# A change to a kernel

A Trainium2 kernel in raw Bass. Each change is traced through the code before it is run; then its result is given, and at the end why.

## The inputs

From the reference program:

~~~python
D_MODEL = 1024
BATCH = 1
SEQ = 256
DEPTH = 1
CHUNK = 64
Q_BLOCK = 128
SSM_WIDTH = D_MODEL // 2
SSM_GROUP = 16
SSM_GROUPS = SSM_WIDTH // SSM_GROUP
SSM_STATE = 64
ATT_HEADS = 4
ATT_SUB_DIM = 64
ATT_V_DIM = 2 * ATT_SUB_DIM
ATT_QK_WIDTH = ATT_HEADS * 2 * ATT_SUB_DIM
ATT_V_WIDTH = ATT_HEADS * ATT_V_DIM
IN_WIDTH = SSM_WIDTH + 2 * ATT_QK_WIDTH + ATT_V_WIDTH + 2 * D_MODEL
N_EXPERTS = 32
TOP_K = 4
D_EXPERT = D_MODEL
SWIGLU_ALPHA = 1.702
SWIGLU_LIMIT = 7.0
MOE_BLOCK = 256
RMS_EPS = 1e-6
kernel_name = "hybrid_s5_diffattn_moe_block"
~~~

The reference program's inputs, by name, type and shape:

~~~text
x: float32 [1, 256, 1024]
norm1_g: float32 [1, 1024]
w_in: float32 [1, 1024, 4096]
b_gate: float32 [1, 2048]
ssm_a_re: float32 [1, 32, 64]
ssm_a_im: float32 [1, 32, 64]
ssm_log_dt: float32 [1, 32]
ssm_b_re: float32 [1, 32, 64, 16]
ssm_b_im: float32 [1, 32, 64, 16]
ssm_c_re: float32 [1, 32, 16, 64]
ssm_c_im: float32 [1, 32, 16, 64]
ssm_d: float32 [1, 512]
ssm_w_glu: float32 [1, 512, 512]
ssm_b_glu: float32 [1, 512]
q_norm_g: float32 [1, 64]
k_norm_g: float32 [1, 64]
lambda_q1: float32 [1, 64]
lambda_k1: float32 [1, 64]
lambda_q2: float32 [1, 64]
lambda_k2: float32 [1, 64]
subln_g: float32 [1, 128]
w_proj_ssm: float32 [1, 512, 1024]
w_proj_att: float32 [1, 512, 1024]
w_out: float32 [1, 1024, 1024]
norm2_g: float32 [1, 1024]
w_router: float32 [1, 1024, 32]
b_router: float32 [1, 32]
w_up: float32 [1, 32, 1024, 2048]
b_up: float32 [1, 32, 2048]
w_down: float32 [1, 32, 1024, 1024]
b_down: float32 [1, 32, 1024]
~~~

## The kernel

This version passes the check below. Parts that the changes do not touch are left out, as marked.

~~~python
import math
from contextlib import ExitStack
import concourse.bass as bass
from concourse import mybir
ALU = mybir.AluOpType
ACT = mybir.ActivationFunctionType
F32 = mybir.dt.float32
I32 = mybir.dt.int32
U32 = mybir.dt.uint32
AX = mybir.AxisListType.X
P = 128
D = 1024
TOK = 256
TT = TOK // P
KT = D // P
G, PS, H = 32, 64, 16
GG = G // 2
S = G * H
# ... lines 19 to 24 left out
E, TOPK = 32, 4
SLOTS = 64
EXTRA = TOK * TOPK // (SLOTS + 1)
# ... lines 28 to 39 left out
SEMS = """diag scale_ps consts a_in c_in b_in vec_in d_in lam_in dve_step pool_step x_sq x_var x_rs xn xT_ps xT dt aT_in
# ... lines 41 to 45 left out
 sig act aT2_ps aT2 ysb summed up_used dn_used bup_used dsel fin fin_out wr_in loop_z u_turn
 ahead_in up_tail dn_tail wg gated first_rows row_left row_right cT g1_in gate_ps out_ps rank routed o_read row_used up_half dn_half fin_right first_in dt_in""".split()
def mixer_and_experts(nc, a, out):
    ctx = ExitStack()
    with ctx:
# ... lines 51 to 65 left out
        UT, DT = KT // 2, KT // 4
# ... lines 67 to 72 left out
        dn_w = [[at(kb, 4, D) for kb in (64, 80)], [at(kb, 4, D) for kb in (176, 120)]]
# ... lines 74 to 91 left out
        hx = at(96, TT, D)
# ... lines 93 to 97 left out
        xnT = at(112, KT, TOK)
        xT = at(84, KT, TOK)
# ... lines 100 to 114 left out
        mixT = at(144, KT, TOK)
# ... lines 116 to 147 left out
        g1 = sm(0, KT)
# ... lines 149 to 170 left out
        g2 = sm(458, KT)
        g2_rows = sm(466, KT)
# ... lines 173 to 179 left out
        hT = at(152, KT, P)
# ... lines 181 to 186 left out
        xg = at(192, KT, SLOTS)
# ... lines 188 to 192 left out
        actT_last = at(144, 4, 2, SLOTS)
        y_s = at(142, 4 * P)
        selw = at(146, TT, P)
        swT = at(147, TT, P)
        swT_last = at(148, TT, P)
        selg = at(197.5, TT, SLOTS)
        R1 = at(192, TT * E)
        wr = at(193, KT, LC)
# ... lines 201 to 212 left out
        before = at(204.5, E)
# ... lines 214 to 221 left out
        B = [ctx.enter_context(nc.psum_tensor(f"bank{i}", [P, 512], F32)) for i in range(8)]
# ... lines 223 to 228 left out
        dn_in = [[ctx.enter_context(nc.semaphore(f"dn{i}_in_{parity}")) for i in range(DT)]
                 for parity in ("even", "odd")]
# ... lines 231 to 234 left out
        def halves(i):
            return slot_of(i).rearrange("p a b -> p (a b)").rearrange("p (k n) -> p k n", k=4)
        def piece(i):
            slot = slot_of(i)
            if i == 0:
                w = a["w_in"][0].rearrange("(k p) n -> p k n", p=P)
                return [(halves(0)[:, 2:4], w[:, 2:4, 0:512])]
            if i < 8:
                w = a["w_in"][0].rearrange("(k p) n -> p k n", p=P)
                return [(halves(i), w[:, 4 * (i % 2):4 * (i % 2) + 4, 512 * (i // 2):512 * (i // 2) + 512])]
# ... lines 245 to 263 left out
            return [(halves(i), w[:, 4 * (c % 2):4 * (c % 2) + 4, 512 * (c // 2):512 * (c // 2) + 512])]
        def first_pairs():
            w = a["w_in"][0].rearrange("(k p) n -> p k n", p=P)
            return [(halves(0)[:, 0:2], w[:, 0:2, 0:512])]
# ... lines 268 to 275 left out
        def _(sp):
            def load_up_tile(b, e, parity, j):
                sp.dma_start(up_w[parity][j],
                             w_up[bass.ds(e, 1), 2 * P * j:2 * P * (j + 1), :]
                             .rearrange("o (p r) (h n) -> p (o r) h n", r=2, h=2)).then_inc(up_in[parity][j], 16)
            def load_dn(b, e, parity, j):
                sp.dma_start(dn_w[parity][j],
                             w_dn[bass.ds(e, 1), 4 * P * j:4 * P * (j + 1), :]
                             .rearrange("o (p r) n -> p (o r) n", p=P)).then_inc(dn_in[parity][j], 16)
            sp.dma_start(hx[:, 0, :], a["x"][0, 0:P, :]).then_inc(x_in[0], 16)
# ... lines 286 to 289 left out
            sp.dma_start(hx[:, 1, :], a["x"][0, P:2 * P, :]).then_inc(x_in[1], 16)
# ... lines 291 to 300 left out
            for i in (*range(21), PIECES - 1, *range(21, PIECES - 1)):
# ... lines 302 to 312 left out
                elif i >= RING:
# ... lines 314 to 318 left out
                elif i == 0:
# ... lines 320 to 379 left out
            def load_up(b, e, parity, order=ORDER):
                for k in range(SHARED):
                    sp.wait_ge(s["up_used"], UT * b - UT + order.index(k) + 1)
                    load_up_tile(b, e, parity, k)
            def load_ahead(b, e, parity):
                sp.wait_ge(s["up_used"], UT * b - UT)
                for k in range(SHARED, UT):
                    load_up_tile(b, e, parity, k)
            def load_downs(b, e, parity):
                for j in range(DT):
                    sp.wait_ge(s["dn_used"], DT * b - 2 * DT + j + 1)
                    load_dn(b, e, parity, j)
# ... lines 392 to 397 left out
            for nth, j in enumerate(ORDER_0[1:]):
                sp.wait_ge(s["up_used"], nth + 2)
# ... lines 400 to 428 left out
                    load_downs(4, 4, 0)
            load_up(5, 5, 1)
            load_ahead(6, 6, 0)
            load_downs(6, 6, 0)
            sp.wait_ge(s["table_in"], 16)
            fourth_last = sp.value_load(table_row[0:1, 2:3], min_val=E - 4, max_val=E + EXTRA - 3)
            last_b = fourth_last + 3
            with sp.Fori(6, TURN, 2) as b:
                this, after, later = expert_of(b), expert_of(b + 1), expert_of(b + 2)
                after_up = expert_of(b + 1)
                load_up(b, this, 0)
                load_ahead(b + 1, after, 1)
                load_downs(b + 1, after, 1)
                load_up(b + 1, after_up, 1)
                load_ahead(b + 2, later, 0)
                load_downs(b + 2, later, 0)
            load_up(TURN, expert_of(TURN), 0)
            load_ahead(TURN + 1, expert_of(TURN + 1), 1)
            with sp.Fori(TURN + 1, last_b, 2) as b:
                this, after, later = expert_of(b), expert_of(b + 1), expert_of(b + 2)
                after_up = expert_of(b + 1)
                load_up(b, this, 1)
                load_downs(b, this, 1)
                load_ahead(b + 1, after, 0)
                load_up(b + 1, after_up, 0)
                load_downs(b + 1, after, 0)
                load_ahead(b + 2, later, 1)
            last = expert_of(last_b)
            sp.wait_ge(s["up_used"], UT * last_b - UT + ORDER_LAST.index(0) + 1)
            load_up_tile(last_b, last, 1, 0)
            sp.wait_ge(s["up_used"], UT * last_b - UT + ORDER_LAST.index(1) + 1)
            for r, arrived in enumerate((s["up_tail"], up_in[1][1])):
                sp.dma_start(up_w[1][1][:, r], w_up[bass.ds(last, 1), 2 * P:4 * P, :]
                             .rearrange("o (p r) (h n) -> r p (o h) n", r=2, h=2)[r]).then_inc(arrived, 16)
            sp.wait_ge(s["dn_used"], DT * last_b - 2 * DT + 1)
            load_dn(last_b, last, 1, 0)
            sp.wait_ge(s["dn_used"], DT * last_b - 2 * DT + 2)
# ... lines 466 to 474 stand in the diff
            steps = [0]
            def link(ins):
                steps[0] += 1
                ins.then_inc(s["pool_step"], 1)
                pool.wait_ge(s["pool_step"], steps[0])
            pool.memset(warm, 0.0).then_inc(s["consts"], 1)
            pool.wait_ge(s["consts"], 1)
            pool.memset(ones, 1.0).then_inc(s["consts"], 1)
            link(pool.memset(ident, 0.0))
            pool.affine_select(out=ident, in_=ident, compare_op=ALU.not_equal, fill=1.0, base=0,
                               pattern=[[-1, P]], channel_multiplier=1).then_inc(s["consts"], 1)
            pool.memset(ltri, 1.0)
            pool.memset(tq, 0.0)
            link(pool.memset(tk, 0.0))
            link(pool.affine_select(out=ltri, in_=ltri, compare_op=ALU.is_gt, fill=0.0, base=0,
                                    pattern=[[1, P]], channel_multiplier=-1))
            for half in range(2):
                lo = 64 * half
                for row in range(2):
                    q0, k0 = P * row, P * row + CHUNK
                    pool.affine_select(out=tq[lo:lo + 64, q0:q0 + CHUNK], in_=tq[lo:lo + 64, q0:q0 + CHUNK],
                                       compare_op=ALU.not_equal, fill=1.0, base=-row,
                                       pattern=[[0, CHUNK]], channel_multiplier=1)
                    last = pool.affine_select(out=tk[lo:lo + 64, k0:k0 + CHUNK],
                                              in_=tk[lo:lo + 64, k0:k0 + CHUNK],
                                              compare_op=ALU.not_equal, fill=-BIG, base=-row,
                                              pattern=[[0, CHUNK]], channel_multiplier=1)
                link(last)
            pool.iota(iota, pattern=[[1, 5 * SLOTS]], base=1, channel_multiplier=0,
                      allow_small_or_imprecise_dtypes=True)
            link(pool.iota(iop, pattern=[[0, 1]], base=-E, channel_multiplier=1,
                           allow_small_or_imprecise_dtypes=True))
            pool.wait_ge(s["xT"], 4)
            pool.wait_ge(s["x_rs"], 3)
            for t in range(TT):
                for half in range(2):
                    o = (slice(None), slice(4 * half, 4 * half + 4), slice(P * t, P * t + P))
# ... lines 512 to 525 left out
            for t, lo in ((0, 64), (1, 0)):
                pool.tensor_copy(qz[lo:lo + 64, t], tq[lo:lo + 64].unsqueeze(1).to_broadcast([64, HEADS, TOK]))
                pool.tensor_copy(kz[lo:lo + 64, t], tk[lo:lo + 64].unsqueeze(1).to_broadcast([64, HEADS, TOK]))\
# ... lines 529 to 551 left out
        def _(pe):
# ... lines 553 to 561 left out
            def idle_products(n):
                for _ in range(n):
                    pe.matmul(B[6][:, 0:P], ones, ones, start=True, stop=True, skip_group_check=True)
# ... lines 565 to 568 left out
            pe.transpose(B[7][:, 0:KT], g1_rows[0:KT, :], ident[0:KT, 0:KT]).then_inc(s["xT_ps"], 1)
            def turn_x(t):
                pe.wait_ge(x_in[t], 16)
                for half in range(2):
                    transposes([(B[2 * t + half][:, P * k:P * k + P],
                                 hx[:, t, P * (4 * half + k):P * (4 * half + k) + P]) for k in range(4)])\
                        .then_inc(s["xT_ps"], 1)
            turn_x(0)
            def z_piece(i, tokens, bank, t):
                piece_arrived(i)
                for k in range(4):
                    last = pe.matmul(B[bank][:, :], tokens[:, 4 * (i % 2) + k, P * t:P * t + P],
                                     halves(i)[:, k, :], start=(i % 2 == 0 and k == 0),
# ... lines 582 to 587 left out
            for k in range(4):
                if k == 2:
                    piece_arrived(0)
                pe.matmul(B[0][:, :], xT[:, k, 0:P], halves(0)[:, k, :], start=(k == 0), stop=False)
# ... lines 592 to 613 left out
            def gate_tile(n):
# ... lines 615 to 620 left out
                for k in range(KT):
                    last = pe.matmul(B[n % 2][:, 0:TOK], slot_of(i)[:, k, P * (n % 2):P * (n % 2) + P],
                                     xnT[:, k, :], start=(k == 0), stop=(k == KT - 1))
# ... lines 624 to 677 left out
            def chunk_outputs():
                pe.wait_ge(s["m_in"], 16 * L * 4)
                pe.wait_ge(s["s_prev"], 2)
                for slot in range(4):
                    def o(q):
                        return B[6 + slot // 2][32 * q:32 * q + 32, 256 * (slot % 2):256 * (slot % 2) + 256]
                    for g2 in range(2):
                        for q in range(4):
                            i = 4 * slot + q
                            pe.matmul(o(q)[:, P * g2:P * g2 + P], SS[:, i, g2, :], CC[:, i, g2, H:H + P],
                                      start=True, stop=False, skip_group_check=True, tile_position=(0, 32 * q))
                    for g2 in range(2):
                        for q in range(4):
                            g = 8 * slot + 2 * q + g2
                            last = pe.matmul(o(q)[:, P * g2:P * g2 + P], U[:, g % 8, g // 8, :], MM[:, 8 * q + 2 * slot + g2, :],
                                             start=False, stop=(g2 == 1), skip_group_check=True,
# ... lines 694 to 739 left out
            for h in range(HEADS):
# ... lines 741 to 751 left out
                elif h == 2:
# ... lines 753 to 763 left out
            for n in range(KT):
# ... lines 765 to 778 left out
                elif n % 2 == 1:
                    last.then_inc(s["ps_ssm"], 1)
            pe.wait_ge(s["oT"], 1)
            for n in range(KT):
# ... lines 783 to 790 left out
                elif n % 2 == 1:
                    last.then_inc(s["ps_att"], 1)
            def up_bias(b, banks=(0, 1)):
                pe.wait_ge(bup_in, 64)
                pe.wait_ge(s["bsel"], b + 1)
                for n in banks:
                    for h in range(2):
                        rows = slice(E * (2 * h + n), E * (2 * h + n) + E)
                        last = pe.matmul(B[n][64 * h:64 * h + 64, :], bsel[rows, :], bup[rows, :],
                                         start=True, stop=False, skip_group_check=True)
                if banks[-1] == 1:
                    last.then_inc(s["bup_used"], 1)
            def turn_h(t, half):
# ... lines 804 to 806 left out
                transposes([(B[4 + half][:, P * k:P * k + P],
                             hx[:, t, P * (4 * half + k):P * (4 * half + k) + P]) for k in range(4)])\
                    .then_inc(s["hT_ps"], 1)
            def turn_last(quarter):
                pe.wait_ge(s["h"], 4 + quarter)
                pe.wait_ge(s["hT"], 2)
                transposes([(B[1 if quarter else 5][:, P * k:P * k + P],
                             hx[:, 1, P * (4 + 2 * quarter + k):P * (4 + 2 * quarter + k) + P]) for k in range(2)])\
                    .then_inc(s["hT_ps"], 1)
            def logits(t, half):
                pe.wait_ge(s["wr_g"], 1)
                pe.wait_ge(s["hT"], 2 * t + half + 1)
                for k in range(4 * half, 4 * half + 4):
                    if t == 1 and k == 6:
                        pe.wait_ge(s["hT"], 5)
                    last = pe.matmul(B[6 + t][:, 0:LC], hT[:, k, :], wr[:, k, :],
                                     start=(k == 0), stop=(k == KT - 1))
                if half == 1:
                    last.then_inc(s["lg_ps"], 1)
            def ranks(t):
                o = B[6]
                pe.wait_ge(s["routed"], t + 1)
                if t == 0:
                    pe.matmul(o[:, E:2 * E], ones, R1[:, 0:E], start=True, stop=False, skip_group_check=True)
                    pe.matmul(o[:, 0:E], ltri, R1[:, 0:E], start=False, stop=True, skip_group_check=True)\
                        .then_inc(s["rk_ps"], 1)
                else:
                    pe.matmul(o[:, E:2 * E], ltri, R1[:, E:], start=False, stop=True, skip_group_check=True)\
                        .then_inc(s["rk_ps"], 1)
            def counts():
                for u in range(TT):
                    last = pe.matmul(B[7][:, 0:E], ones, R1[:, E * u:E * u + E], start=(u == 0), stop=(u == 1),
                                     skip_group_check=True)
                last.then_inc(s["rk_ps"], 1)
            for t in range(TT):
                for i in range(21, PIECES):
# ... lines 843 to 846 left out
                    if t == 1 and c >= 2:
                        for half in range(2):
                            for k in range(4):
                                if c == 3 and half == 1 and k == 2:
                                    turn_last(0)
                                last = pe.matmul(B[0 if half else 3][:, 0:256], mixT[:, 4 * (c - 2) + k, P:2 * P],
                                                 halves(i)[:, k, 256 * half:256 * half + 256],
# ... lines 854 to 862 left out
                    for k in range(4):
                        last = pe.matmul(B[2 * t + c // 2][:, :], mixT[:, 4 * (c % 2) + k, P * t:P * t + P],
                                         halves(i)[:, k, :], start=(c % 2 == 0 and k == 0),
# ... lines 866 to 871 left out
                    elif t == 1 and c == 1:
                        logits(0, 0)
                        logits(0, 1)
            def gather_first(t, columns=range(2)):
                pe.wait_ge(s["sel"], t + 1)
                for j in columns:
                    for n in range(2):
                        last = pe.matmul(B[2 + j][64 * n:64 * n + 64, 0:256], selg[:, t, :],
                                         hx[:, t, 512 * n + 256 * j:512 * n + 256 * j + 256],
                                         start=(t == 0), stop=(t == TT - 1), skip_group_check=True)
                    if t == TT - 1:
                        last.then_inc(s["first_rows"], 1)
            def turn_first(j):
                pe.wait_ge(s["row_right"] if j else s["row_left"], 1)
                transposes([(B[2 + j][:, P * r:P * r + P], xrow[:, P * (2 * j + r):P * (2 * j + r) + P])
                            for r in range(2)]).then_inc(s["xg_ps"], 1)
            def dense():
                pe.matmul(B[5][:, 0:256], ident, hx[:, 0, 0:256], start=True, stop=True, skip_group_check=True)
            gather_first(0, (0,))
            turn_last(1)
            logits(1, 1)
            gather_first(0, (1,))
            up_bias(0)
            ranks(1)
            dense()
            def gather(nth):
                pe.wait_ge(s["sel"], nth + 1)
                for t in range(TT):
                    for n in range(2):
                        last = pe.matmul(B[2][64 * n:64 * n + 64, :], selg[:, t, :],
                                         hx[:, t, 512 * n:512 * n + 512], start=(t == 0), stop=(t == TT - 1),
                                         skip_group_check=True)
                last.then_inc(s["xr_ps"], 1)
            def turn_rows(nth):
                pe.wait_ge(s["xrow"], nth - 1)
                transposes([(B[2][:, P * j:P * j + P], xrow[:, P * j:P * j + P]) for j in range(4)])\
                    .then_inc(s["xg_ps"], 1)
            def scatter(tokens=range(TT), turned=swT, opening=False):
                for t in tokens:
                    for n in range(2):
# ... lines 912 to 925 stand in the diff
                transposes([(B[3][:, P * t:P * t + P], selw[:, t, :]) for t in range(TT)])\
                    .then_inc(s["swt_ps"], 1)
            def turn_weights():
                pe.wait_ge(s["gw"], 1)
                transposes([(B[4][0:2 * E, P * t:P * t + P], gw[:, t].rearrange("p n e -> p (n e)")) for t in range(TT)]).then_inc(s["gT_ps"], 1)
            def weighted_biases():
                pe.wait_ge(s["gT"], 1)
                pe.wait_ge(s["bd_in"], 32)
                for t in range(TT):
                    for n in range(2):
                        rows = slice(E * n, E * n + E)
                        pe.matmul(B[4 + 2 * t + n][:, :], gwT[rows, P * t:P * t + P], bdn[rows, :],
                                  start=False, stop=False, skip_group_check=True)
            def residual():
                for t in range(TT):
                    for n in range(2):
# ... lines 942 to 962 stand in the diff
                order = ORDER_0 if first else ORDER_LAST if last_block or next_to_last else ORDER
                for j in order:
                    if first and j == 1:
                        pe.wait_ge(s["xg"], 2)
                    if last_block and j == order[-1]:
                        pass
                    elif j < SHARED:
                        if not (ahead and j == 0):
                            pe.wait_ge(up_in[parity][j], 16 * b + 16)
                    else:
                        if ahead and j == SHARED:
                            pe.wait_ge(s["ahead_in"], 16 * (6 if b == 1 else 11))
                        pe.wait_ge(up_in[parity][j], 8 * b + (8 if parity else 16))
                    by_row = [(r, n) for r in range(2) for n in range(2)]
                    by_bank = [(r, n) for n in range(2) for r in range(2)]
                    rows = [[up_w[parity][j][:, r, q // 2, 512 * (q % 2):512 * (q % 2) + 512] for q in range(4)]
                            for r in range(2)]
                    if ahead and j == 0:
                        rows = [ahead_row, rows[0]]
                    if last_block and j == order[-1]:
                        by_bank = by_row
                        pe.wait_ge(s["up_tail"], 16)
                    for r, n in (by_bank if j == order[-1] else by_row):
                        if last_block and j == order[-1] and (r, n) == (1, 0):
                            pe.wait_ge(up_in[parity][j], 16 * b + 16)
                        for h in range(2):
                            last = pe.matmul(B[n][64 * h:64 * h + 64, :], xg[:, 2 * j + r, :],
                                             rows[r][2 * h + n],
                                             start=False, stop=(j == order[-1] and r == 1),
                                             skip_group_check=True)
                        if first and j == 0 and (r, n) == by_row[1]:
                            last.then_inc(s["row_used"], 1)
                        if j == order[-1] and (r, n) == (1, 0):
                            last.then_inc(s["up_half"], 1)
                    last.then_inc(s["up_used"], 1)
                    if last_block and j == order[1]:
                        pe.wait_ge(s["ysb"], b)
# ... lines 1000 to 1002 left out
                elif not first:
                    pe.wait_ge(s["ysb"], b)
# ... lines 1005 to 1016 left out
                    .then_inc(s["aT2_ps"], 1)
                if last_block:
                    scatter(tokens=(1,))
                if not last_block:
                    pe.wait_ge(s["glu_sb"], 2 * b + 2)
                    if not first:
                        up_bias(b + 1)
                    turn_rows(b + 2)
                pe.wait_ge(s["aT2"], b + 1)
                if last_block:
                    last_products(b, parity)
                for k in range(0 if last_block else KT):
                    if k % 4 == 0:
                        pe.wait_ge(dn_in[parity][k // 4], 8 * b + (8 if parity else 16))
                    for n in range(2):
                        last = pe.matmul(B[3][64 * n:64 * n + 64, :], actT[:, k % 4, k // 4, :],
                                         dn_w[parity][k // 4][:, k % 4, 512 * n:512 * n + 512],
                                         start=(k == 0), stop=(k == KT - 1), skip_group_check=True)
                    if k % 4 == 3:
                        last.then_inc(s["dn_used"], 1)
                if first:
                    up_bias(1)
                    turn_weights()
            gather_first(1)
            counts()
            turn_first(0)
            turn_first(1)
            expert_block(0, 0, first=True)
            pe.wait_ge(s["table_in"], 16)
            fourth_last = pe.value_load(table_row[0:1, 2:3], min_val=E - 4, max_val=E + EXTRA - 3)
            last_b = fourth_last + 3
            expert_block(1, 1, ahead=True, opening=True)
            expert_block(2, 0)
            expert_block(3, 1, ahead=True)
            expert_block(4, 0, biased=True)
            with pe.Fori(5, last_b - 2, 2) as b:
                expert_block(b, 1)
                expert_block(b + 1, 0)
# ... lines 1055 to 1063 stand in the diff
                .then_inc(s["dt_in"], 16)
            act.dma_start(g1_rows[0:KT, :], a["norm1_g"][0].rearrange("(k p) -> k p", p=P)).then_inc(s["g1_in"], 16)
            for src, o in ((a["ssm_a_re"], 0), (a["ssm_a_im"], 1)):
                act.dma_start(natA[0:GG, o, :], src[0].rearrange("(g t) p -> g (t p)", t=2))\
                    .then_inc(s["a_in"], 16)
            act.wait_ge(s["consts"], 1)
            act.activation(warm, warm, ACT.Exp)
            act.wait_ge(s["dt_in"], 16)
            act.activation(dts[0:GG], dts[0:GG], ACT.Exp).then_inc(s["dt"], 1)
            for t in range(TT):
                act.wait_ge(x_in[t], 16)
                act.activation(x_junk[:, t, :], hx[:, t, :], ACT.Square, accum_out=xs[:, t:t + 1])\
                    .then_inc(s["x_sq"], 1)
                act.wait_ge(s["x_var"], t + 1)
                act.activation(xr[:, t:t + 1], xs[:, t:t + 1], ACT.Sqrt).then_inc(s["x_rs"], 1)
            act.wait_ge(s["act_in"], 1)
            act.activation(mg[:, 0, :], pa[:, 2, :], ACT.Exp)
            act.activation(mg[:, 1, :], pa[:, 2, :], ACT.Exp, scale=float(L))
            act.wait_ge(s["scale_ps"], 1)
            act.activation(x_scale, B[7][:, 0:TOK], ACT.Copy).then_inc(s["x_rs"], 1)
            act.activation(tr[:, 3, :], tr[:, 2, :], ACT.Sin)
            act.activation(tr[:, 4, :], tr[:, 1, :], ACT.Sin).then_inc(s["sincos"], 1)
            for t in range(TT):
                act.wait_ge(piece_used, 2)
                act.activation(u_tm[:, t, :], B[t][:, :], ACT.Copy, scale=xr[:, t:t + 1]).then_inc(s["u_sb"], 1)
            act.wait_ge(s["act_in"], 2)
            act.activation(lamv[:, 0:2], lamv[:, 2:4], ACT.Exp).then_inc(s["lam_n"], 1)
            def stack(n, dense, stacked):
                act.wait_ge(s["cp_ready"], n + 1)
                for t in range(2):
                    last = act.activation(stacked[64 * n:64 * n + 64, :, t, :], dense[64 * t:64 * t + 64], ACT.Copy)
                return last
            def norm_squares(n, dst):
                act.wait_ge(piece_used, 4 + 2 * n)
                for t in range(TT):
                    act.activation(dst[:, t, :], B[2 + 2 * n + t][:, :], ACT.Square)\
                        .then_inc(s["q_sq"], 1)
            stack(0, c_re.rearrange("p g e h -> p g (e h)"), CC).then_inc(s["stacked"], 1)
# ... lines 1102 to 1108 left out
            act.activation(uc2.rearrange("p r s h -> p s r h"), uc.rearrange("p s (r h) -> p s r h", h=H),
                           ACT.Copy).then_inc(s["u_turn"], 1)
# ... lines 1111 to 1113 left out
            for t in range(TT):
                act.activation(v_tm[:, t, :], B[6 + t][:, :], ACT.Copy).then_inc(s["v_sb"], 1)
# ... lines 1116 to 1125 left out
            for f in range(8):
                act.wait_ge(s["wT_ps"], f + 1)
                act.activation(WIN_M[:, 2 * f:2 * f + 2].rearrange("p a b c -> p (a b c)"),
                               B[4 + f % 4][:, :], ACT.Copy).then_inc(s["wT_sb"], 1)
            for f in range(2):
                act.wait_ge(s["kk_ps"], f + 1)
                act.activation(KK[:, 2 * f:2 * f + 2].rearrange("p a b c -> p (a b c)"),
                               B[4 + f][:, :], ACT.Copy).then_inc(s["kk_sb"], 1)
            for m in range(2):
                act.wait_ge(s["U_ps"], m + 1)
                act.activation(U[:, 4 * m:4 * m + 4].rearrange("p a b c -> p (a b c)"),
                               B[6 + m][:, :], ACT.Copy).then_inc(s["U_sb"], 1)
            gate(2)
            for m in range(2):
                act.wait_ge(s["st_ps"], m + 1)
                act.activation(S_sb[:, 2 * m:2 * m + 2].rearrange("p a b c -> p (a b c)"),
                               B[6 + m][:, :], ACT.Copy).then_inc(s["st_sb"], 1)
            gate(3)
            def chunk_outputs():
                for m in range(2):
                    act.wait_ge(s["y_ps"], m + 1)
                    for i in range(2):
                        act.activation(Y_sb[:, :, 2 * m + i].rearrange("p t g h -> p g t h"),
                                       B[6 + m][:, 256 * i:256 * i + 256]
                                       .rearrange("p (g t h) -> p g t h", g=2, h=H),
                                       ACT.Copy).then_inc(s["y_sb"], 1)
# ... lines 1152 to 1166 left out
            def turned(u):
# ... lines 1168 to 1171 left out
                act.activation(wTs[:, u % 2, 0:t + 1, :].rearrange("p a b -> p (a b)"),
                               B[2 + u % 2][:, 0:P * (t + 1)], ACT.Copy).then_inc(s["w_sb"], 1)
            def turned_w_glu():
                act.wait_ge(s["y_ps"], 2)
                act.wait_ge(slot_in[16 % RING], 16 * sum(len(piece(j)) for j in range(16 % RING, 17, RING)))
                for q in range(4):
                    last = act.activation(wg[:, q].rearrange("p c (t r) -> p c t r", t=4),
                                          pv(16)[:, q, :].rearrange("p (t c r) -> p c t r", t=4, c=4), ACT.Copy)
# ... lines 1180 to 1199 left out
            for h in range(HEADS):
# ... lines 1201 to 1204 left out
                elif h == 3:
# ... lines 1206 to 1215 left out
                elif h == 2:
# ... lines 1217 to 1221 left out
            def h_square(t, half):
# ... lines 1223 to 1225 left out
                act.activation(h_junk, hx[:, t, 512 * half:512 * half + 512],
                               ACT.Square, accum_out=xs2[:, t, half:half + 1]).then_inc(s["x_sq"], 1)
            def h_turned(t, half):
# ... lines 1229 to 1231 left out
                act.activation(hT[:, 4 * half:4 * half + 4, :],
                               B[4 + half][:, :].rearrange("p (k n) -> p k n", k=4),
                               ACT.Copy).then_inc(s["hT"], 1)
# ... lines 1235 to 1244 left out
            for quarter, total in enumerate((xs2[:, 1, 1:2], xs_right)):
                act.wait_ge(s["h"], 4 + quarter)
                act.wait_ge(s["x_sq"], 5 + quarter)
                act.activation(h_junk[:, 0:256], hx[:, 1, 512 + 256 * quarter:768 + 256 * quarter],
                               ACT.Square, accum_out=total).then_inc(s["x_sq"], 1)
                act.wait_ge(s["hT_ps"], 4 + quarter)
                act.activation(hT[:, 4 + 2 * quarter:6 + 2 * quarter, :],
                               B[1 if quarter else 5][:, 0:256].rearrange("p (k n) -> p k n", k=2),
                               ACT.Copy).then_inc(s["hT"], 1)
            h_scale(1)
            act.wait_ge(s["first_rows"], 1)
            act.activation(xrow.rearrange("q (j r p) -> q j r p", j=2, r=2)[:, 0],
                           B[2][:, 0:256].rearrange("q (p r) -> q r p", r=2), ACT.Copy).then_inc(s["row_left"], 1)
            act.wait_ge(s["top_e"], 1)
            for t in range(TT):
                act.activation(top_w[:, t, 0:TOPK], top_v[:, t, 0:TOPK], ACT.Exp,
                               bias=xs[:, t:t + 1], accum_out=xr[:, t:t + 1]).then_inc(s["top_x"], 1)
            def gathered_rows(nth):
                act.wait_ge(s["xr_ps"], nth - 1)
                act.activation(xrow.rearrange("q (j r p) -> q j r p", j=2, r=2),
                               B[2][:, :].rearrange("q (j p r) -> q j r p", j=2, r=2), ACT.Copy).then_inc(s["xrow"], 1)
            def selection_turned(b, home):
                act.wait_ge(s["swt_ps"], b + 1)
                act.activation(home.rearrange("p a b -> p (a b)"), B[3][:, 0:2 * P], ACT.Copy).then_inc(s["swT"], 1)
            def expert_block(b, last_block=False):
                if last_block:
                    selection_turned(b, swT_last)
                for n in range(2):
                    act.wait_ge(s["glu_sb"], 2 * b + n + 1)
                    act.activation(part(sig_t, n), part(glu_t, n), ACT.Sigmoid, scale=ALPHA).then_inc(s["sig"], 1)
                if not last_block:
                    selection_turned(b, swT)
                    gathered_rows(b + 2)
                act.wait_ge(s["aT2_ps"], b + 1)
                act.activation((actT_last if last_block else actT).rearrange("p a b c -> p (a b c)"), B[3][:, :], ACT.Copy)\
                    .then_inc(s["aT2"], 1)
                for c in range(2 if last_block else 0):
                    if c == 0:
                        act.wait_ge(s["dn_half"], 1)
                    else:
                        act.wait_ge(s["dn_used"], DT * b + 1)
                    act.activation(y_s[:, 256 * c:256 * c + 256], B[3 - c][:, 0:256], ACT.Copy)\
                        .then_inc(s["ysb"], 1)
                if not last_block:
                    act.wait_ge(s["dn_used"], DT * b + DT)
                    act.activation(y_s, B[3][:, :], ACT.Copy).then_inc(s["ysb"], 1)
            act.wait_ge(s["loop_z"], 1)
            expert_block(0)
            act.wait_ge(s["table_in"], 16)
            fourth_last = act.value_load(table_row[0:1, 2:3], min_val=E - 4, max_val=E + EXTRA - 3)
            last_b = fourth_last + 3
# ... lines 1296 to 1307 stand in the diff
            def link(ins):
                steps[0] += 1
                ins.then_inc(s["dve_step"], 1)
                dve.wait_ge(s["dve_step"], steps[0])
            TTo, TS, STT = dve.tensor_tensor, dve.tensor_scalar, dve.scalar_tensor_tensor
            def turned(t, half):
                dve.wait_ge(s["xT_ps"], 2 * t + half + 2)
                TTo(xT[:, 4 * half:4 * half + 4, P * t:P * t + P],
                    B[2 * t + half][:, :].rearrange("p (k n) -> p k n", k=4),
                    g1[:, 4 * half:4 * half + 4].unsqueeze(2).to_broadcast([P, 4, P]), ALU.mult)\
                    .then_inc(s["xT"], 1)
            def x_variance(t):
                x_rms = xs[:, t:t + 1]
                dve.wait_ge(s["x_sq"], t + 1)
                link(TS(x_rms, x_rms, 1.0 / D, EPS, ALU.mult, ALU.add))
                dve.reciprocal(x_rms, x_rms).then_inc(s["x_var"], 1)
            dve.wait_ge(s["xT_ps"], 1)
            link(dve.tensor_copy(g1, B[7][:, 0:KT]))
            for half in range(2):
                turned(0, half)
            dve.wait_ge(s["dt"], 1)
            dve.wait_ge(s["a_in"], 32)
            dtb = dts[0:GG].unsqueeze(2).to_broadcast([GG, 2, PS])
            for i in range(2):
                last = TTo(natA[0:GG, 2 + i, :].rearrange("p (t n) -> p t n", t=2),
                           natA[0:GG, i, :].rearrange("p (t n) -> p t n", t=2), dtb, ALU.mult)
            last.then_inc(s["aT_in"], 1)
            x_variance(0)
            for half in range(2):
                turned(1, half)
            x_variance(1)
            dve.wait_ge(s["x_rs"], 2)
            for t in range(TT):
                last = TS(diag[:, t, :], ident, xr[:, t:t + 1], None, ALU.mult)
            last.then_inc(s["diag"], 1)
            dve.wait_ge(s["aT_ps"], 1)
            link(dve.tensor_copy(pa.rearrange("p a b -> p (a b)"), B[4][:, 0:4 * GG]))
            kk, r, rc = tr[:, 0, :], tr[:, 1, :], tr[:, 2, :]
# ... lines 1346 to 1477 left out
            for n, (dst, gain) in enumerate(((qz, qg), (kz, kg))):
                for t in range(TT):
                    dve.wait_ge(s["qkT_ps"], 2 * n + t + 1)
                    for sub in range(2):
                        o = slice(64 * sub, 64 * sub + 64)
# ... lines 1483 to 1525 left out
            w = slice(0, NC - 1)
            TTo(i0[:, :, w], i1[:, :, w], Rr[:, :, w], ALU.mult)
            link(TTo(i2[:, :, w], i3[:, :, w], Ri[:, :, w], ALU.mult))
            def stack_states(n, combine):
                for t in range(2):
                    o = slice(64 * t, 64 * t + 64)
# ... lines 1532 to 1542 left out
            for m in range(2):
                dve.wait_ge(s["gelu_sq"], m + 1)
                o = slice(4 * m, 4 * m + 4)
# ... lines 1546 to 1592 left out
            TTo(wr[:, :, 0:E], wr[:, :, 0:E], g2.unsqueeze(2).to_broadcast([P, KT, E]), ALU.mult)\
                .then_inc(s["wr_g"], 1)
            def h_add(t, n):
                dve.wait_ge(s["out_ps"], 2 * t + n + 1)
                TTo(hx[:, t, 512 * n:512 * n + 512], hx[:, t, 512 * n:512 * n + 512],
                    B[2 * t + n][:, :], ALU.add).then_inc(s["h"], 1)
            def h_add_quarter(quarter):
                c = 256 * quarter
                dve.wait_ge(s["out_ps"], 4 + quarter)
                TTo(hx[:, 1, 512 + c:768 + c], hx[:, 1, 512 + c:768 + c], B[0 if quarter else 3][:, 0:256], ALU.add)\
# ... lines 1603 to 1650 left out
            def gathered(nth):
                dve.wait_ge(s["xg_ps"], nth + 1)
# ... lines 1653 to 1707 left out
            last.then_inc(s["gw"], 1)
            dve.wait_ge(s["gw"], 1)
            one_hot(selw, 0, 0, True).then_inc(s["dsel"], 1)
            link(TS(ovf, cnt, float(SLOTS), None, ALU.is_gt))
            link(STT(ovf, cnt, 2.0 * SLOTS, ovf, ALU.is_gt, ALU.add))
            link(STT(ovf, cnt, 3.0 * SLOTS, ovf, ALU.is_gt, ALU.add))
            link(dve.tensor_tensor_scan(cum, ones[:, 0:E], ovf, 0.0, ALU.mult, ALU.add))
            link(TS(before, cum, iop, None, ALU.is_le))
            dve.tensor_reduce(tabf[:, 0:1], before, AX, ALU.add)
            link(TTo(ovt, before, ovf, ALU.mult))
            link(dve.tensor_reduce(tabf[:, 1:2], ovt, AX, ALU.add))
            link(TS(tabf[:, 3:4], iop, 0.0, None, ALU.is_lt))
            link(TS(tabf[:, 4:5], iop, float(E), tabf[:, 3:4], ALU.add, ALU.mult))
            link(TTo(tabf[:, 0:1], tabf[:, 0:1], tabf[:, 4:5], ALU.add))
            link(TS(tabf[:, 5:6], tabf[:, 0:1], float(E), 4.0 * SLOTS, ALU.is_ge, ALU.mult))
            link(TS(tabf[:, 0:1], tabf[:, 0:1], float(E - 1), None, ALU.min))
            link(TTo(tabf[:, 1:2], iop, tabf[:, 1:2], ALU.subtract))
            link(TS(tabf[:, 1:2], tabf[:, 1:2], 1.0, float(SLOTS), ALU.add, ALU.mult))
            link(TS(tabf[:, 3:4], tabf[:, 3:4], -1.0, 1.0, ALU.mult, ALU.add))
            link(TTo(tabf[:, 1:2], tabf[:, 1:2], tabf[:, 3:4], ALU.mult))
            link(TS(tabf[:, 1:2], tabf[:, 1:2], 0.0, 3.0 * SLOTS, ALU.max, ALU.min))
            link(TTo(tabf[:, 1:2], tabf[:, 1:2], tabf[:, 5:6], ALU.max))
            link(TS(tabf[:, 2:3], cum[:, E - 1:E], 0.5, 0.5 * E + 0.25, ALU.mult, ALU.add))
            link(TS(tabf[:, 2:3], tabf[:, 2:3], ROUND, None, ALU.add))
            link(TS(tabf[:, 2:3], tabf[:, 2:3], ROUND, 2.0, ALU.subtract, ALU.mult))
            link(TS(tabf[:, 2:3], tabf[:, 2:3], 4.0, None, ALU.subtract))
            dve.tensor_copy(table_i[:, 0:3], tabf[:, 0:3]).then_inc(s["table"], 1)
            dve.wait_ge(s["loop_z"], 1)
            expert_block(0, None, (1, 0))
            dve.wait_ge(s["gT_ps"], 1)
            dve.tensor_copy(gwT[0:2 * E], B[4][0:2 * E, 0:TOK]).then_inc(s["gT"], 1)
            dve.wait_ge(s["table_in"], 16)
            fourth_last = dve.value_load(table_row[0:1, 2:3], min_val=E - 4, max_val=E + EXTRA - 3)
            last_b = fourth_last + 3
            def entry(b):
                return [dve.value_load(table_row[0:1, bass.ds(3 * b + n, 1)], min_val=0, max_val=m)
                        for n, m in ((0, E - 1), (1, 4 * SLOTS))]
# ... lines 1745 to 1753 stand in the diff
        "w_router", "b_router", "w_up", "b_up", "w_down", "b_down"]
def kernel(**inputs):
    import numpy as np
    import concourse.bacc as bacc
    from concourse.bass_utils import run_bass_kernel_spmd
    nc = bacc.Bacc("TRN2", target_bir_lowering=False, num_devices=1)
    arrays, aps = {}, {}
    for name in _INS:
        v = np.ascontiguousarray(inputs[name])
        arrays[f"in_{name}"] = v
        aps[name] = nc.dram_tensor(f"in_{name}", v.shape, mybir.dt.from_np(v.dtype), kind="ExternalInput").ap()
    out = nc.dram_tensor("out_y", (1, TOK, D), F32, kind="ExternalOutput").ap()
    mixer_and_experts(nc, aps, out)
    r = run_bass_kernel_spmd(nc, [arrays], core_ids=[0])
    return r.results[0]["out_y"]
~~~

## The check

Each version is built for the chip and then run in the instruction-level simulator with its race detector on. The run must end, and the outputs must be finite and agree with the reference within bounds. A version can fail by a data race, a semaphore race, a deadlock, NaN or inf, wrong values, a read of memory that it has not written, or a refusal by the build. The simulator fills memory that was never written with NaN and refuses most reads of bytes that still belong to an earlier tile. The race detector takes semaphore waits and drains, with what follows from them, as order. Queue order serves between TensorE's matmuls and transposes, except in the row-tile case below; on another engine it does not order a compute instruction's write after an earlier compute instruction's read, whatever the distance. It also counts as data races, when nothing orders them, two engines on one PSUM bank and 32-partition quadrant, reads included; two matmuls from different row tiles of one tiling mode into one bank and quadrant; and two Pool instructions in which different Q7 cores both read or both write the same 16 partitions, the cores being counted from each operand's start partition. A wait on an engine's compute instruction covers its earlier compute instructions. Most reads of SBUF or PSUM bytes last written under another tensor's name are refused, padding included.

## Change 1, to the kernel above

~~~diff
--- before.py
+++ after.py
@@ -466,9 +466,10 @@
             for half, arrived in enumerate((s["dn_tail"], dn_in[1][1])):
                 sp.dma_start(dn_w[1][1][:, 2 * half:2 * half + 2], w_dn[bass.ds(last, 1), 4 * P:8 * P, :]
                              .rearrange("o (p q r) n -> q p (o r) n", q=2, r=2)[half]).then_inc(arrived, 16)
-            for t in range(TT):
-                sp.wait_ge(s["fin"], 1 + t)
-                sp.dma_start(out[0, P * t:P * t + P, 0:512], hx[:, t, 0:512]).then_inc(s["fin_out"], 16)
+            for nth, t, n in ((1, 1, 0), (2, 0, 0), (3, 0, 1)):
+                sp.wait_ge(s["fin"], nth)
+                sp.dma_start(out[0, P * t:P * t + P, 512 * n:512 * n + 512],
+                             hx[:, t, 512 * n:512 * n + 512]).then_inc(s["fin_out"], 16)
             sp.wait_ge(s["fin_out"], 64)
         @block.gpsimd
         def _(pool):
@@ -912,14 +913,13 @@
                         r = slice(64 * n, 64 * n + 64)
                         pe.matmul(B[4 + 2 * t + n][:, :], turned[r, t, :], y_s[r, :], start=opening,
                                   stop=False, skip_group_check=True)
-            def scatter_last(c):
-                cols = slice(256 * c, 256 * c + 256)
-                for t in range(TT):
-                    for n in range(2):
-                        r = slice(64 * n, 64 * n + 64)
-                        product = pe.matmul(B[4 + 2 * t + n][:, cols], swT_last[r, t, :], y_s[r, cols], start=False,
-                                            stop=(c == 1), skip_group_check=True)
-                    if c == 1:
+            def scatter_last(n):
+                cols = slice(256 * n, 256 * n + 256)
+                for t, c in ((0, 0), (1, 1), (1, 0), (0, 1)):
+                    r = slice(64 * c, 64 * c + 64)
+                    product = pe.matmul(B[4 + 2 * t + n][:, 256 * c:256 * c + 256], swT_last[r, t, :], y_s[r, cols],
+                                        start=False, stop=True, skip_group_check=True)
+                    if (t, c) in ((1, 0), (0, 1)):
                         product.then_inc(s["summed"], 1)
             def turn_selection(b):
                 pe.wait_ge(s["dsel"], b + 1)
@@ -942,21 +942,30 @@
                         pe.matmul(B[4 + 2 * t + n][:, :], ident, hx[:, t, 512 * n:512 * n + 512],
                                   start=False, stop=False, skip_group_check=True)
             def last_products(b, parity):
+                def product(k, n):
+                    for c in range(2):
+                        col = 512 * n + 256 * c
+                        last = pe.matmul(B[3 - n][64 * c:64 * c + 64, 0:256], actT_last[:, k % 4, k // 4, :],
+                                         dn_w[parity][k // 4][:, k % 4, col:col + 256],
+                                         start=(k == 0), stop=(k == KT - 1), skip_group_check=True)
+                    return last
                 pe.wait_ge(dn_in[parity][0], 8 * b + (8 if parity else 16))
-                for lo, hi, halves in ((0, KT // 2, (0, 1)), (KT // 2, KT, (0,)), (KT // 2, KT, (1,))):
-                    for k in range(lo, hi):
-                        if k == KT - 4:
-                            pe.wait_ge(s["dn_tail"], 16)
-                        elif k == KT - 2:
-                            pe.wait_ge(dn_in[parity][1], 8 * b + (8 if parity else 16))
-                        for c in halves:
-                            for n in range(2):
-                                col = 512 * n + 256 * c
-                                last = pe.matmul(B[3 - c][64 * n:64 * n + 64, 0:256], actT_last[:, k % 4, k // 4, :],
-                                                 dn_w[parity][k // 4][:, k % 4, col:col + 256],
-                                                 start=(k == 0), stop=(k == KT - 1), skip_group_check=True)
-                    if hi == KT:
-                        last.then_inc(s["dn_used"] if halves[0] else s["dn_half"], 1)
+                for k in range(KT // 2):
+                    for n in range(2):
+                        product(k, n)
+                for k in range(KT // 2, KT):
+                    if k == KT - 4:
+                        pe.wait_ge(s["dn_tail"], 16)
+                    elif k == KT - 2:
+                        pe.wait_ge(dn_in[parity][1], 8 * b + (8 if parity else 16))
+                    last = product(k, 0)
+                last.then_inc(s["dn_half"], 1)
+                for k in range(KT // 2, KT):
+                    if k == KT - 2:
+                        pe.wait_ge(s["ysb"], b + 1)
+                        scatter_last(0)
+                    last = product(k, 1)
+                last.then_inc(s["dn_used"], 1)
             def expert_block(b, parity, first=False, ahead=False, next_to_last=False, last_block=False,
                              opening=False, biased=False):
                 pe.wait_ge(s["xg"], 1 if first else b + 2)
@@ -1055,9 +1064,8 @@
             expert_block(last_b - 2, 1)
             expert_block(last_b - 1, 0, next_to_last=True)
             expert_block(last_b, 1, last_block=True)
-            for c in range(2):
-                pe.wait_ge(s["ysb"], fourth_last + 4 + c)
-                scatter_last(c)
+            pe.wait_ge(s["ysb"], fourth_last + 5)
+            scatter_last(1)
         @block.scalar
         def _(act):
             act.dma_start(dts[0:GG], a["ssm_log_dt"][0].rearrange("(g t) -> g t", t=2))\
@@ -1296,12 +1304,10 @@
             with act.Fori(1, last_b) as b:
                 expert_block(b)
             expert_block(last_b, last_block=True)
-            for t in range(TT):
-                act.wait_ge(s["summed"], t + 1)
-                act.activation(hx[:, t, 512:], B[5 + 2 * t][:, :], ACT.Copy).then_inc(s["fin_right"], 1)
-            for t in range(TT):
-                act.wait_ge(s["fin_right"], 1 + t)
-                act.dma_start(out[0, P * t:P * t + P, 512:], hx[:, t, 512:]).then_inc(s["fin_out"], 16)
+            act.wait_ge(s["summed"], 3)
+            act.activation(hx[:, 1, 512:], B[7][:, :], ACT.Copy).then_inc(s["fin_right"], 1)
+            act.wait_ge(s["fin_right"], 1)
+            act.dma_start(out[0, P:2 * P, 512:], hx[:, 1, 512:]).then_inc(s["fin_out"], 16)
         @block.vector
         def _(dve):
             steps = [0]
@@ -1745,9 +1751,9 @@
             with dve.Fori(1, last_b) as b:
                 expert_block(b, entry(b), entry(b + 1))
             expert_block(last_b, entry(last_b), None)
-            for t in range(TT):
-                dve.wait_ge(s["summed"], t + 1)
-                dve.tensor_copy(hx[:, t, 0:512], B[4 + 2 * t][:, :]).then_inc(s["fin"], 1)
+            for nth, t, n in ((1, 1, 0), (2, 0, 0), (4, 0, 1)):
+                dve.wait_ge(s["summed"], nth)
+                dve.tensor_copy(hx[:, t, 512 * n:512 * n + 512], B[4 + 2 * t + n][:, :]).then_inc(s["fin"], 1)
 _INS = ["x", "norm1_g", "w_in", "b_gate", "ssm_a_re", "ssm_a_im", "ssm_log_dt", "ssm_b_re", "ssm_b_im",
         "ssm_c_re", "ssm_c_im", "ssm_d", "ssm_w_glu", "ssm_b_glu", "q_norm_g", "k_norm_g", "lambda_q1",
         "lambda_k1", "lambda_q2", "lambda_k2", "subln_g", "w_proj_ssm", "w_proj_att", "w_out", "norm2_g",
~~~

### Trace

1. Hunks in order.
 - SP tail: three stores of `hx` quarters `(t,n)` = (1,0), (0,0), (0,1), gated by `fin` 1, 2, 3, instead of two left-half stores.
 - `scatter_last(n)`: the argument now names the 512-column half. `c` names the 64-row half of `y_s`/`swT_last` and the 256-column half of bank `4 + 2t + n`. `summed` gets two increments per call.
 - `last_products`: bank `3 - n`, partitions `64c`; `scatter_last(0)` is moved between k = 5 and k = 6 of the second half. It uses `dn_half`, `dn_used` and `ysb`.
 - PE tail: one wait on `ysb` at `fourth_last + 5`, then `scatter_last(1)`.
 - ACT tail: one copy from B[7] into `hx[:, 1, 512:]` at `summed` 3, then one store.
 - DVE tail: copies of B[6], B[4] and B[5] at `summed` 1, 2 and 4, with three `fin` increments.

2. Does the new layout still give the right numbers? `product(k, n)` writes `B[3 - n][64 * c:64 * c + 64, 0:256]` from weight columns 512n + 256c. ACT, unchanged, copies `B[3 - c][:, 0:256]` to `y_s[:, 256 * c:...]`. So B[3] goes to y_s columns 0:256 (n = 0) and B[2] to 256:512 (n = 1), and y_s row half c holds weight columns 512n + 256c. The scatter reads `y_s[r, cols]` with r = 64c and cols = 256n, and writes `B[4 + 2 * t + n][:, 256 * c:256 * c + 256]`, which is output column 512n + 256c. That matches. `swT_last[r, t, :]` served both row halves for the same slots before, since n = 0 and n = 1 carried the same rows, so exchanging n for c keeps the selection. The values are consistent.

3. Accumulation bits in the products. At k = 0 the c = 0 matmul starts on partitions 0–63 of B[3] and the c = 1 matmul on 64–127. The Trainium skill's PSUM page says `first_mm` clears bank × written quadrants only, so neither clears the other. The same holds for B[2]. The contraction covers 128 partitions, so these use one row tile. Closed.

4. Waits in `last_products`. k = 0..3 runs for both n after `dn_in[1][0]`. At k = 4 the wait is `dn_tail` 16, and at k = 6 `dn_in[1][1]`. The n = 1 pass over k = 4..7 comes later on the same queue, so its weights have arrived too.

5. Can the new inner wait deadlock? `dn_half` is incremented after `product(7, 0)`. ACT waits `dn_half` 1, copies B[3] and raises `ysb`. Blocks 0..b-1 gave b, so it becomes b+1. PE waits `pe.wait_ge(s["ysb"], b + 1)` at k = 6 of the n = 1 pass, after the `dn_half` increment. Nothing ACT needs for c = 0 lies behind that wait. Then `product(7, 1)` raises `dn_used` to DT*b + 1, ACT copies B[2] and `ysb` reaches b+2 = `fourth_last + 5`. No cycle.

6. PSUM banks between engines in that window. While ACT reads B[3], PE writes B[2] for k = 4, 5, and B[3] is not written again. After `scatter_last(0)` PE writes B[2], and ACT reads B[2] only after `dn_used`. While ACT writes `y_s[:, 256:512]`, the scatter of n = 0 reads columns 0:256. Closed.

7. `summed`. `scatter_last(0)` runs `(0,0), (1,1), (1,0), (0,1)`: value 1 after (1,0), when both halves of B[6] are issued, and value 2 after (0,1), when B[4] is complete. `scatter_last(1)` gives 3 for B[7] and 4 for B[5]. DVE reads B[6] at 1, B[4] at 2 and B[5] at 4; ACT reads B[7] at 3. The bank numbers match, and a wait on a PE instruction covers its earlier ones. During DVE's copies of B[6] and B[4], PE writes only B[2], B[5] and B[7].

8. `fin` and `fin_out`. DVE raises `fin` to 1, 2, 3 in the order (1,0), (0,0), (0,1), the order of SP's stores. Three SP stores and one ACT store give 4·16 = 64, equal to `sp.wait_ge(s["fin_out"], 64)`. All four quarters of `out` are written. `fin_right` reaches 1 and ACT waits for 1.

9. Overwriting `hx`: the PE reads of it (`residual`, gathers) come before the products on the queue, and `summed` covers them. ACT's B[7] copy touches right columns of t = 1 while DVE writes the other quarters. Disjoint.

10. Row tiles in `scatter_last`. Both operands are sliced by `r = slice(64 * c, 64 * c + 64)`, so the contraction has 64 rows. The Trainium skill's TensorE page says the row position follows the operands' start partition: c = 0 sits in row tile 0 and c = 1 in row tile 64. The output is all 128 partitions, four quadrants. Do both row tiles reach one bank? For n = 0:
 - (0,0): row tile 0, B[4][:, 0:256].
 - (1,1): row tile 64, B[6][:, 256:512].
 - (1,0): row tile 0, B[6][:, 0:256].
 - (0,1): row tile 64, B[4][:, 256:512].
 B[6] is written by row tile 64 and at once by row tile 0; B[4] likewise by (0,0) and (0,1). The columns are disjoint, but the conflict counts by bank and quadrant, not address.

11. Does anything order (1,1) before (1,0)? They are adjacent on the queue, with no wait between them; the increment on (1,0) is waited for only by DVE. The PSUM page says two TensorE writes from different row tiles of one tiling mode into one bank × quadrant raise the collision error, and queue order does not serve across row tiles. The interleaved order leaves row tile 0's own (0,0) → (1,0), which does not order (1,1). The replaced code used `B[4 + 2 * t + n]` with `r = slice(64 * n, ...)`, so each bank had a single row tile; the new code ties the row tile to c and breaks that. `scatter_last(1)` repeats it on B[7] and B[5].

12. Relation to the earlier `scatter(tokens=(1,))` of the last block: it writes B[6] from row tile 0 and B[7] from row tile 64. PE then waits for `aT2`, which follows the transposes issued before that scatter. That does not cover the scatter itself, but the later `ysb` wait follows `dn_half` on a later PE instruction, and so covers it. Closed.

13. Weighing: values, semaphore counts, liveness and output coverage all close. Two matmuls from row tiles 64 and 0 write all quadrants of B[6] with no order, regardless of schedule. The forecast is a data race, first met in `scatter_last(0)` between (1,1) and (1,0), with the same pattern on B[4], B[7] and B[5].

Verdict before the run: it fails with a data race (chance of passing: 5 in 100).

### Result

The version failed with a data race.

~~~text
PsumBankConflict: PSUM bank conflict (core 0): PE WRITE(bank6) and the earlier PE WRITE(bank6) both use PSUM bank 6, partitions 0-31, and nothing orders them: the earlier instruction is PE instruction #2897 and engine PE is only synchronized with PE instructions through #2891. PSUM collision: two Tensor Engine matmuls from different row tiles (stationary operands at SBUF partitions 64 and 0, tiling mode 64x128) write the same PSUM bank quadrant (partitions 0-127 and 0-127) without ordering. The PE array runs different row tiles of one tiling mode concurrently; on trn2 this is NRT error 1004 (PSUM_COLLISION) at 4 or more fp32 columns per matmul and silently wrong sums at 1-2 columns.
Prior Instruction I-2605 :  PE Matmult out=[dt.float32@bank6_set+256:[[512, 128], [1, 256]]] in=[dt.float32@arena_set+3427840:[[52992, 64], [1, 256]], dt.float32@arena_set+3429504:[[52992, 64], [1, 128]]] start_tensor_calc=False stop_tensor_calc=True tile_size=(64, 128) tile_position=(64, 0) 
Current Instruction I-2606 :  PE Matmult out=[dt.float32@bank6_set:[[512, 128], [1, 256]]] in=[dt.float32@arena_set+36352:[[52992, 64], [1, 256]], dt.float32@arena_set+38016:[[52992, 64], [1, 128]]] start_tensor_calc=False stop_tensor_calc=True tile_size=(64, 128) tile_position=(0, 0)  update:S[summed]++1
~~~

## Trying a fix

Steps 10 and 11 found this fault. Prior I-2605 is `(1,1)` at tile position (64, 0), `bank6_set+256`; current I-2606 is `(1,0)` at (0, 0), `bank6_set`. PE was synchronized only through #2891, so #2897 was uncovered. B[4], B[7] and B[5] need the same order.

~~~diff
--- before.py
+++ after.py
@@ -916,9 +916,11 @@
             def scatter_last(n):
                 cols = slice(256 * n, 256 * n + 256)
-                for t, c in ((0, 0), (1, 1), (1, 0), (0, 1)):
+                for t, c in ((0, 0), (1, 0), (1, 1), (0, 1)):
+                    if (t, c) == (1, 1):
+                        pe.wait_ge(s["summed"], 3 * n + 1)
                     r = slice(64 * c, 64 * c + 64)
                     product = pe.matmul(B[4 + 2 * t + n][:, 256 * c:256 * c + 256], swT_last[r, t, :], y_s[r, cols],
                                         start=False, stop=True, skip_group_check=True)
-                    if (t, c) in ((1, 0), (0, 1)):
+                    if (t, c) != (0, 0):
                         product.then_inc(s["summed"], 1)
             def turn_selection(b):
@@ -1305,5 +1307,5 @@
                 expert_block(b)
             expert_block(last_b, last_block=True)
-            act.wait_ge(s["summed"], 3)
+            act.wait_ge(s["summed"], 5)
             act.activation(hx[:, 1, 512:], B[7][:, :], ACT.Copy).then_inc(s["fin_right"], 1)
             act.wait_ge(s["fin_right"], 1)
@@ -1752,5 +1754,5 @@
                 expert_block(b, entry(b), entry(b + 1))
             expert_block(last_b, entry(last_b), None)
-            for nth, t, n in ((1, 1, 0), (2, 0, 0), (4, 0, 1)):
+            for nth, t, n in ((2, 1, 0), (3, 0, 0), (6, 0, 1)):
                 dve.wait_ge(s["summed"], nth)
                 dve.tensor_copy(hx[:, t, 512 * n:512 * n + 512], B[4 + 2 * t + n][:, :]).then_inc(s["fin"], 1)
~~~

Each call finishes its row tile 0 products, waits on `(1,0)`, which also covers `(0,0)`, then issues row tile 64. `summed` now counts 1, 2, 3 and 4, 5, 6; B[6], B[4], B[7] and B[5] are complete at 2, 3, 5 and 6, matching the readers. The awaited increment precedes its wait on the queue, so no deadlock arises. A hidden fault in the unrun tail or a left-out use of `summed` remains the main risk; both look unlikely. Chance of passing: 88 in 100.

The patched version passed the check.

The pass confirms that a completed wait between the row tiles satisfies the race detector and that the renumbered `summed` waits agree; the patched version was not run on a chip. The patch cures the fault, on B[4], B[5] and B[7] too. It gives up the interleaved order of the two row tiles and any overlap between them within a call. The quarters, their stores and the early `scatter_last(0)` remain, and no printed line needs the same repair.

## Why change 1 failed

The deciding rule is in the message and on the PSUM page of the Trainium skill: two row tiles of one tiling mode must not write one bank and quadrant unordered, and disjoint columns do not help. Before the change, `r = slice(64 * n, 64 * n + 64)` tied the row half to the bank `B[4 + 2 * t + n]`, so these products gave each bank one row tile.

A chip would be harmed: with 256 fp32 columns per matmul, the page reports error 1004.

The trace in hindsight. The forecast of the trace was right, and steps 10 and 11 decided it. Step 6 says that the scatter of n = 0 reads columns 0:256 while ACT writes `y_s[:, 256:512]`. That overlap cannot occur: ACT waits for the `dn_used` increment on `product(7, 1)`, which follows `scatter_last(0)` on the queue and so covers it. The step's conclusion holds. Step 7 is also false where it says "During DVE's copies of B[6] and B[4], PE writes only B[2], B[5] and B[7]". In the failing version `summed` reaches 1 at (1,0), and (0,1) into B[4] is issued after it, so B[4] may be written during the B[6] copy. DVE reads B[4] only at `summed` 2, so this opens no conflict. Step 9 rests on left-out lines for where `residual` is called. The conflicts on B[4], B[7] and B[5] were never reported, since the check stopped at bank 6; the patched version orders all four pairs.

To carry over. When a change alters which row tile writes which bank, list the row tile, bank and quadrants of each matmul, and look for a wait or drain that orders different row tiles of one tiling mode wherever they write one bank and quadrant.
